# A change to a kernel

A Trainium2 kernel in Tile. Each change is traced through the code before it is run; then its result is given, and at the end why.

## The reference

~~~python
import jax, jax.numpy as jnp
from jax import lax
import numpy as np
D_MODEL = 1024
BATCH = 1
SEQ = 512
DEPTH = 2
CHUNK = 64
Q_BLOCK = 128
N_A_LAYERS = DEPTH // 2
N_B_LAYERS = DEPTH - N_A_LAYERS
CONV_WIDTH = 31
D_FF = 4 * D_MODEL
N_HEADS = 8
QK_NOPE_DIM = 128
QK_ROPE_DIM = 64
QK_HEAD_DIM = QK_NOPE_DIM + QK_ROPE_DIM
V_HEAD_DIM = 128
Q_LORA_RANK = 384
KV_LORA_RANK = 256
ROPE_BASE = 10000.0
RMS_EPS = 1e-6
LN_EPS = 1e-5
kernel_name = "yoco_conformer_conv_mla_hybrid"
def rms_norm(x, g):
    xf = x.astype(jnp.float32)
    y = xf * lax.rsqrt(jnp.mean(xf * xf, axis=-1, keepdims=True) + RMS_EPS)
    return (y * g.astype(jnp.float32)).astype(x.dtype)
def layer_norm(x, g, b):
    xf = x.astype(jnp.float32)
    mu = jnp.mean(xf, axis=-1, keepdims=True)
    xc = xf - mu
    var = jnp.mean(xc * xc, axis=-1, keepdims=True)
    y = xc * lax.rsqrt(var + LN_EPS) * g.astype(jnp.float32) + b.astype(jnp.float32)
    return y.astype(x.dtype)
def rope_tables(seq):
    inv = 1.0 / (ROPE_BASE ** (jnp.arange(0, QK_ROPE_DIM, 2, dtype=jnp.float32) / QK_ROPE_DIM))
    pos = jnp.arange(seq, dtype=jnp.float32)
    ang = pos[:, None] * inv[None, :]
    return jnp.cos(ang), jnp.sin(ang)
def apply_rope(x, cos, sin):
    xf = x.astype(jnp.float32)
    half = QK_ROPE_DIM // 2
    x1, x2 = xf[..., :half], xf[..., half:]
    out = jnp.concatenate([x1 * cos - x2 * sin, x1 * sin + x2 * cos], axis=-1)
    return out.astype(x.dtype)
def conformer_conv(h, w_pw1, b_pw1, w_dw, b_dw, ln_g, ln_b, w_pw2, b_pw2):
    u = h @ w_pw1 + b_pw1
    a, gate = jnp.split(u, 2, axis=-1)
    u = a * jax.nn.sigmoid(gate)
    u = jnp.pad(u, ((0, 0), (CONV_WIDTH - 1, 0), (0, 0)))
    u = lax.conv_general_dilated(u, w_dw[:, None, :], window_strides=(1,), padding='VALID',
                                 dimension_numbers=('NWC', 'WIO', 'NWC'),
                                 feature_group_count=D_MODEL) + b_dw
    u = jax.nn.silu(layer_norm(u, ln_g, ln_b))
    return u @ w_pw2 + b_pw2
def squared_relu_mlp(h, w1, w2):
    return jnp.square(jax.nn.relu(h @ w1)) @ w2
def mla_shared_kv(h, kv_in_g, w_dkv, kv_norm_g, w_kr, w_uk, w_uv, cos, sin):
    b, s, _ = h.shape
    hn = rms_norm(h, kv_in_g)
    c_kv = rms_norm(hn @ w_dkv, kv_norm_g)
    k_rope = apply_rope(hn @ w_kr, cos, sin)
    k_nope = (c_kv @ w_uk).reshape(b, s, N_HEADS, QK_NOPE_DIM)
    v = (c_kv @ w_uv).reshape(b, s, N_HEADS, V_HEAD_DIM)
    return k_nope, k_rope, v
def mla_attention(hn, w_dq, q_norm_g, w_uq, w_o, k_nope, k_rope, v, cos, sin):
    b, s, _ = hn.shape
    q = (rms_norm(hn @ w_dq, q_norm_g) @ w_uq).reshape(b, s, N_HEADS, QK_HEAD_DIM)
    q_nope = q[..., :QK_NOPE_DIM]
    q_rope = apply_rope(q[..., QK_NOPE_DIM:], cos[:, None, :], sin[:, None, :])
    scale = QK_HEAD_DIM ** -0.5
    key_chunk = jnp.arange(s) // CHUNK
    def block(i):
        start = i * Q_BLOCK
        qn = lax.dynamic_slice_in_dim(q_nope, start, Q_BLOCK, axis=1)
        qr = lax.dynamic_slice_in_dim(q_rope, start, Q_BLOCK, axis=1)
        sc = (jnp.einsum('bqhd,bkhd->bhqk', qn, k_nope, preferred_element_type=jnp.float32)
              + jnp.einsum('bqhr,bkr->bhqk', qr, k_rope, preferred_element_type=jnp.float32)) * scale
        q_chunk = (start + jnp.arange(Q_BLOCK)) // CHUNK
        mask = key_chunk[None, :] <= q_chunk[:, None]
        sc = jnp.where(mask[None, None], sc, -jnp.inf)
        p = jax.nn.softmax(sc, axis=-1).astype(v.dtype)
        return jnp.einsum('bhqk,bkhd->bqhd', p, v)
    o = lax.map(block, jnp.arange(s // Q_BLOCK))
    o = jnp.transpose(o, (1, 0, 2, 3, 4)).reshape(b, s, N_HEADS * V_HEAD_DIM)
    return o @ w_o
def setup_inputs(seed: int = 0) -> dict:
    key = jax.random.key(seed)
    ks = jax.random.split(key, 40)
    f32 = jnp.float32
    def nrm(k, shape, fan_in):
        return jax.random.normal(k, shape, f32) * (fan_in ** -0.5)
    def gain(k, shape):
        return 1.0 + 0.1 * jax.random.normal(k, shape, f32)
    def bias(k, shape):
        return 0.02 * jax.random.normal(k, shape, f32)
    D = D_MODEL
    return {
        "x": jax.random.normal(ks[0], (BATCH, SEQ, D), f32),
        "mix_pre_g": gain(ks[1], (DEPTH, D)),
        "mix_post_g": gain(ks[2], (DEPTH, D)),
        "ffn_pre_g": gain(ks[3], (DEPTH, D)),
        "ffn_post_g": gain(ks[4], (DEPTH, D)),
        "w_ff1": nrm(ks[5], (DEPTH, D, D_FF), D),
        "w_ff2": nrm(ks[6], (DEPTH, D_FF, D), D_FF),
        "conv_w_pw1": nrm(ks[7], (N_A_LAYERS, D, 2 * D), D),
        "conv_b_pw1": bias(ks[8], (N_A_LAYERS, 2 * D)),
        "conv_w_dw": nrm(ks[9], (N_A_LAYERS, CONV_WIDTH, D), CONV_WIDTH),
        "conv_b_dw": bias(ks[10], (N_A_LAYERS, D)),
        "conv_ln_g": gain(ks[11], (N_A_LAYERS, D)),
        "conv_ln_b": bias(ks[12], (N_A_LAYERS, D)),
        "conv_w_pw2": nrm(ks[13], (N_A_LAYERS, D, D), D),
        "conv_b_pw2": bias(ks[14], (N_A_LAYERS, D)),
        "mla_w_dq": nrm(ks[15], (N_B_LAYERS, D, Q_LORA_RANK), D),
        "mla_q_norm_g": gain(ks[16], (N_B_LAYERS, Q_LORA_RANK)),
        "mla_w_uq": nrm(ks[17], (N_B_LAYERS, Q_LORA_RANK, N_HEADS * QK_HEAD_DIM), Q_LORA_RANK),
        "mla_w_o": nrm(ks[18], (N_B_LAYERS, N_HEADS * V_HEAD_DIM, D), N_HEADS * V_HEAD_DIM),
        "kv_in_g": gain(ks[19], (D,)),
        "kv_w_dkv": nrm(ks[20], (D, KV_LORA_RANK), D),
        "kv_norm_g": gain(ks[21], (KV_LORA_RANK,)),
        "kv_w_kr": nrm(ks[22], (D, QK_ROPE_DIM), D),
        "kv_w_uk": nrm(ks[23], (KV_LORA_RANK, N_HEADS * QK_NOPE_DIM), KV_LORA_RANK),
        "kv_w_uv": nrm(ks[24], (KV_LORA_RANK, N_HEADS * V_HEAD_DIM), KV_LORA_RANK),
    }
def reference(x, mix_pre_g, mix_post_g, ffn_pre_g, ffn_post_g, w_ff1, w_ff2,
              conv_w_pw1, conv_b_pw1, conv_w_dw, conv_b_dw, conv_ln_g, conv_ln_b,
              conv_w_pw2, conv_b_pw2, mla_w_dq, mla_q_norm_g, mla_w_uq, mla_w_o,
              kv_in_g, kv_w_dkv, kv_norm_g, kv_w_kr, kv_w_uk, kv_w_uv):
    cos, sin = rope_tables(x.shape[1])
    h = x
    k_nope = k_rope = v = None
    for layer in range(DEPTH):
        if layer == N_A_LAYERS:
            k_nope, k_rope, v = mla_shared_kv(h, kv_in_g, kv_w_dkv, kv_norm_g, kv_w_kr,
                                              kv_w_uk, kv_w_uv, cos, sin)
        hn = rms_norm(h, mix_pre_g[layer])
        if layer < N_A_LAYERS:
            a = layer
            m = conformer_conv(hn, conv_w_pw1[a], conv_b_pw1[a], conv_w_dw[a], conv_b_dw[a],
                               conv_ln_g[a], conv_ln_b[a], conv_w_pw2[a], conv_b_pw2[a])
        else:
            bl = layer - N_A_LAYERS
            m = mla_attention(hn, mla_w_dq[bl], mla_q_norm_g[bl], mla_w_uq[bl], mla_w_o[bl],
                              k_nope, k_rope, v, cos, sin)
        h = h + rms_norm(m, mix_post_g[layer])
        f = squared_relu_mlp(rms_norm(h, ffn_pre_g[layer]), w_ff1[layer], w_ff2[layer])
        h = h + rms_norm(f, ffn_post_g[layer])
    return h
_drawn_inputs = setup_inputs
def setup_inputs(seed=0):
    import zlib
    import numpy as np
    out = dict(_drawn_inputs(seed))
    spreads = {}
    factors = {'conv_b_pw1': 2.948, 'conv_ln_b': 2.856, 'mla_q_norm_g': 3.893}
    for name, (base, spread) in spreads.items():
        noise = np.random.default_rng([zlib.crc32(name.encode()), seed]).standard_normal(out[name].shape)
        drawn = base * np.exp(spread * noise) if base else spread * noise
        out[name] = __import__('jax').numpy.asarray(drawn.astype(out[name].dtype))
    for name, factor in factors.items():
        out[name] = (out[name] * factor).astype(out[name].dtype)
    return out
~~~

## The kernel

This version passes the check below. Parts that the changes do not touch are left out, as marked.

~~~python
from contextlib import ExitStack
import concourse.bass as bass
import concourse.tile as tile
from concourse import mybir
from concourse.masks import make_identity
from concourse._compat import with_exitstack
F32 = mybir.dt.float32
F32R = mybir.dt.float32r
AF = mybir.ActivationFunctionType
ALU = mybir.AluOpType
PSUM = bass.MemoryType.PSUM
P = 128
T = 512
D = 1024
KT = D // P
TAPS = 31
PAD = TAPS - 1
NH = 8
RMS_EPS = 1e-6
LN_EPS = 1e-5
NEG = -1.0e30
FULL = (0, T)
HA = (0, T // 2)
HB = (T // 2, T // 2)
VEC = {}
# ... lines 26 to 36 left out
NVEC = _n
PROJECTIONS = {
# ... lines 39 to 50 left out
BLK = {}
_cols, _names = [], []
GAINS = {"dq": "mix_pre1", "dkv": "kvin_g", "kr": "kvin_g"}
def _blk(name, cols=1024):
    BLK[name] = len(_cols)
    _names.append(name)
    _cols.append(cols)
for _c in range(8):
    _blk(("pw1", _c))
# ... lines 60 to 62 left out
def _ff(layer):
    for q in range(4):
        for m in range(8):
            _blk(("ff1", layer, q, m))
        for m in range(8):
            _blk(("ff2", layer, q, m))
# ... lines 69 to 76 left out
        _blk(_key, {"uv": 512, "uqr": 384, "uq": 384, "uk": 256}[_key[0]])
for _m in range(8):
    _blk(("wo", _m))
_ff(1)
NBLK = len(_cols)
CONV = "VGVVTTTT"
R = 4
NJ = 9
GROUPS = P // 32
LN_ORDER = (0, 2, 1, 4, 3, 5, 6, 7)
T_BLOCKS = [c for c in range(KT) if CONV[c] == "T"]
CW_COLS = GROUPS * NJ * R
class View:
    def __init__(self, tile, path=()):
        self.tile, self.path = tile, path
    def _then(self, name, *a, **k):
        return View(self.tile, self.path + ((name, a, k),))
    def __getitem__(self, key):
        return self._then("__getitem__", key)
    def bitcast(self, dt):
        return self._then("bitcast", dt)
    def rearrange(self, pattern, **k):
        return self._then("rearrange", pattern, **k)
    def to_broadcast(self, shape):
        return self._then("to_broadcast", shape)
    def on(self, ap):
        for name, a, k in self.path:
            ap = getattr(ap, name)(*a, **k)
        return ap
class Tag:
    def __init__(self, pool, name, count, shape, fifo):
        self.pool, self.name, self.count, self.shape, self.fifo = pool, name, count, shape, fifo
        self.tiles = []
        self.model = self.make(f"{name}_", F32, 0)
    def make(self, name, dtype, place):
        return self.pool.tile(self.shape, dtype, tag=f"{self.name}{place}", name=name, bufs=1)
class Tile:
    def __init__(self, tag, dtype):
        self.tag, self.n, self.dtype = tag, len(tag.tiles), dtype
        self.users, self.live = [], []
        self.real = None
class Op:
    def __init__(self, n):
        self.n, self.ways = n, []
        self.succs, self.npreds, self.tiles = [], 0, []
    def choose(self, way):
        self.engine, self.method, self.args, self.kwargs, self.cost = way
class Engine:
    def __init__(self, program, name):
        self.program, self.name = program, name
    def __getattr__(self, method):
        return lambda *a, **k: self.program.record((self.name, method, a, k))
ENGINES = ("tensor", "vector", "scalar", "gpsimd", "sync")
SAME = {"tensor": 0.0, "vector": 130.0, "scalar": 130.0, "gpsimd": 100.0, "sync": 0.0}
OTHER = 190.0
FLEX = ("pw2", "uq", "uk", "uv", "uqr", "wo")
WSTEP = 512
TAPS_AFTER = {5: (4,), 7: (5, 6)}
VG = ("vector", "gpsimd")
HOLD, SLACK = -1.0, 1000.0
def _size(ap):
    n = 1
    for _, c in list(ap.ap)[1:]:
        n *= c
    return n
def _box(ap, whole):
    if whole:
        return (0, 1 << 30, 0, 1 << 30)
    dims = list(ap.ap)
    p0, c0 = divmod(ap.offset, dims[0][0])
    return (p0, p0 + dims[0][1], c0, c0 + 1 + sum((n - 1) * s for s, n in dims[1:]))
def _meet(a, b):
    return a[0] < b[1] and b[0] < a[1] and a[2] < b[3] and b[2] < a[3]
class Program:
    def __init__(self, nc):
        self.nc, self.ops = nc, []
        for e in ENGINES:
            setattr(self, e, Engine(self, e))
    def tile(self, tag, dtype=F32):
        t = Tile(tag, dtype)
        tag.tiles.append(t)
        return View(t)
    def model(self, view):
        t = view.tile
        return view.on(t.tag.model if t.dtype == F32 else t.tag.model.bitcast(t.dtype))
    def record(self, *ways):
        op = Op(len(self.ops))
        self.ops.append(op)
        for engine, method, args, kwargs in ways:
            outs, ins = [], []
            for i, a in enumerate(args):
                if isinstance(a, View):
                    (outs if i == 0 else ins).append(a)
            for k, a in kwargs.items():
                if isinstance(a, View):
                    (outs if k in ("out", "accum_out") else ins).append(a)
            aps = [self.model(v) for v in outs], [self.model(v) for v in ins]
            if not op.ways:
                for write, views in ((False, ins), (True, outs)):
                    for view, ap in zip(views, aps[0 if write else 1]):
                        self.touch(op, view.tile, write, _box(ap, ap.tensor.space != bass.MemoryType.SB))
            op.ways.append((engine, method, args, kwargs, self.cost(engine, method, kwargs, *aps)))
        op.choose(op.ways[0])
    def copy(self, out, in_, engines=("scalar", "vector")):
        ways = {
            "scalar": ("scalar", "activation", (out, in_, AF.Copy), {}),
            "vector": ("vector", "tensor_copy", (), {"out": out, "in_": in_}),
            "gpsimd": ("gpsimd", "tensor_copy", (), {"out": out, "in_": in_}),
        }
        self.record(*[ways[e] for e in engines])
    def square(self, out, in_, engines=("scalar", "vector")):
        ways = {"scalar": ("scalar", "activation", (out, in_, AF.Square), {})}
        for e in ("vector", "gpsimd"):
            ways[e] = (e, "tensor_tensor", (), {"out": out, "in0": in_, "in1": in_, "op": ALU.mult})
        self.record(*[ways[e] for e in engines])
    def binary(self, engines, **k):
        self.record(*[(e, "tensor_tensor", (), k) for e in engines])
    def touch(self, op, t, write, box):
        if not t.users or t.users[-1] is not op:
            t.users.append(op)
            op.tiles.append(t)
        keep = []
        for o, w, b in t.live:
            if (w or write) and o is not op and _meet(b, box):
                self.edge(o, op)
                inside = box[0] <= b[0] and b[1] <= box[1] and box[2] <= b[2] and b[3] <= box[3]
                if write and inside:
                    continue
            keep.append((o, w, b))
        keep.append((op, write, box))
        t.live = keep
    def edge(self, a, b):
        if a.succs and a.succs[-1] is b:
            return
        a.succs.append(b)
        b.npreds += 1
    def cost(self, engine, method, kwargs, outs, ins):
        n = max([_size(a) for a in outs + ins] or [1])
        if engine == "tensor":
            n = _size(outs[0])
            if ins[0].dtype == F32R:
                return 2.0 + max(107.0, n / 2.4)
            return 2.0 + max(214.0, n / 0.6)
        few = sum(_size(a) == 1 for a in ins) if n > 8 else 0
        psum = any(a.tensor.space == PSUM for a in outs + ins)
        if engine == "vector":
            wide = [a for a in ins if _size(a) > 1]
            rate = 1.042 if len(wide) > 1 or psum else 0.521
            return 68 + rate * n + 62 * few
        if engine == "scalar":
            if method == "dma_start":
                return 60.0
            few += "accum_out" in kwargs
            return (51 if psum else 94) + 0.833 * n + 93 * few
        if engine == "gpsimd":
            if method == "dma_start":
                return 1040.0
            return 150 + 2.1 * n if len(ins) > 1 else 36 + 0.84 * n
        return 450.0
    def arrival(self, op, end, state):
        if "dma" not in op.method:
            return end
        n = max(_size(self.model(v)) for v in list(op.args) + list(op.kwargs.values()) if isinstance(v, View))
        state[0] = max(state[0], end + 650) + n * 1.42
        return state[0] + 850
    def due(self, start):
        for op in reversed(self.ops):
            late = start[op.n] if op.engine == "tensor" else 1e12
            for s in op.succs + op.slot_succs:
                lat = SAME[op.engine] if s.engine == op.engine else OTHER
                late = min(late, s.due - lat - op.cost - (2000 if op.engine == "sync" else 0))
            op.due = late
            op.rank = op.n if op.engine == "tensor" else late
    def slots(self, tags):
        for op in self.ops:
            op.slot_succs = []
        for tag in tags:
            if not tag.fifo:
                continue
            order = sorted((t for t in tag.tiles if t.users), key=lambda t: t.users[0].n)
            for a, b in zip(order, order[tag.count:]):
                for u in a.users[-2:]:
                    u.slot_succs.append(b.users[0])
    def schedule(self, tags):
        from heapq import heappush, heappop
        for op in self.ops:
            op.left, op.at, op.done, op.held = op.npreds, 0.0, False, 0.0
        for tag in tags:
            tag.order = sorted((t for t in tag.tiles if t.users), key=lambda t: t.users[0].n)
            for i, t in enumerate(tag.order):
                t.rank, t.place, t.remaining, t.end = i, None, len(t.users), 0.0
            tag.free = [(0.0, p) for p in range(tag.count)]
            tag.low, tag.waiting = 0, []
        clock = dict.fromkeys(ENGINES, 0.0)
        future = {e: [] for e in ENGINES}
        avail = {e: [] for e in ENGINES}
        plan = {e: sorted((op for op in self.ops if op.ways[0][0] == e), key=lambda op: op.rank) for e in ENGINES}
        head = dict.fromkeys(ENGINES, 0)
        dma = [0.0]
        start = [0.0] * len(self.ops)
        sequence = []
        def earlier(tag, t):
            while tag.low < len(tag.order) and tag.order[tag.low].place is not None:
                tag.low += 1
            return sum(tag.order[i].place is None for i in range(tag.low, t.rank))
        def later(op, at):
            for way in op.ways:
                heappush(future[way[0]], (at, op.n, op))
        def wake(tag, now):
            for op in tag.waiting:
                later(op, now)
            tag.waiting = []
        def blocked(op, now):
            for t in op.tiles:
                if t.place is not None:
                    continue
                if len(t.tag.free) <= earlier(t.tag, t):
                    t.tag.waiting.append(op)
                    return True
                soon = min(t.tag.free)[0]
                if soon > now:
                    later(op, soon)
                    return True
            return False
        def better(op, e, cost, now):
            for f, _, _, _, c in op.ways:
                if f != e:
                    queue = sum(o.cost for _, _, o in avail[f] if not o.done and o is not op and o.rank < op.rank)
                    done = max(clock[f], now) + queue + c
                    if done < now + cost or (c > cost and done + SLACK < op.rank):
                        return True
            return False
        def urgent(op, e, cost, now):
            if op.held > HOLD:
                return False
            return any(
                at < now + cost - 100 and not o.done and o.rank + SLACK < op.rank for at, _, o in future[e]
            )
        for op in self.ops:
            if not op.left:
                later(op, 0.0)
        while len(sequence) < len(self.ops):
            best = None
            for e in ENGINES:
                if avail[e]:
                    t = clock[e]
                elif future[e]:
                    t = max(clock[e], future[e][0][0])
                else:
                    continue
                if best is None or t < best[0]:
                    best = (t, e)
            if best is None:
                raise RuntimeError("no order")
            now, e = best
            clock[e] = now
            while future[e] and future[e][0][0] <= now:
                _, _, op = heappop(future[e])
                if not op.done:
                    heappush(avail[e], (op.rank, op.n, op))
            op = None
            while avail[e]:
                _, _, o = heappop(avail[e])
                if o.done or blocked(o, now):
                    continue
                way = next(w for w in o.ways if w[0] == e)
                if len(o.ways) > 1 and better(o, e, way[4], now):
                    heappush(future[e], (now + 150, o.n, o))
                    continue
                if e != "tensor" and urgent(o, e, way[4], now):
                    o.held += 150
                    heappush(future[e], (now + 150, o.n, o))
                    continue
                op = o
                break
            if op is None:
                continue
            op.choose(way)
            op.done = True
            for t in op.tiles:
                if t.place is None:
                    t.place = min(t.tag.free)[1]
                    t.tag.free.remove(min(t.tag.free))
                    wake(t.tag, now)
            start[op.n] = now
            sequence.append((op, way))
            end = now + op.cost
            clock[e] = end
            there = self.arrival(op, end, dma)
            for t in op.tiles:
                t.end = max(t.end, there + OTHER)
                t.remaining -= 1
                if not t.remaining:
                    t.tag.free.append((t.end, t.place))
                    wake(t.tag, now)
            for s in op.succs:
                same = len(s.ways) == 1 and s.engine == e
                s.at = max(s.at, there + (SAME[e] if same else OTHER))
                s.left -= 1
                if not s.left:
                    later(s, s.at)
        return max(clock.values()), start, sequence
    def run(self, tags, rounds=8):
        self.slots(tags)
        pace, start = 0.0, [0.0] * len(self.ops)
        for op in self.ops:
            start[op.n] = pace
            if op.engine == "tensor":
                pace += op.cost
        best = None
        for _ in range(rounds):
            self.due(start)
            span, start, sequence = self.schedule(tags)
            if best is None or span < best[0]:
                self.start = start
                best = span, sequence, {t: t.place for tag in tags for t in tag.tiles}
        span, sequence, places = best
        self.span = span
        def real(a):
            if not isinstance(a, View):
                return a
            t = a.tile
            if t.real is None:
                t.real = t.tag.make(f"{t.tag.name}{t.n}", t.dtype, places[t])
            return a.on(t.real)
        for op, way in sequence:
            op.choose(way)
            self.issue(op, [real(a) for a in op.args], {k: real(a) for k, a in op.kwargs.items()})
    def issue(self, op, args, kwargs):
        return getattr(getattr(self.nc, op.engine), op.method)(*args, **kwargs)
@with_exitstack
def trunk(ctx: ExitStack, tc: tile.TileContext, xT, wts, vec, rope, cw, out):
    pool = ctx.enter_context(tc.tile_pool(name="sb", bufs=1))
    psum = ctx.enter_context(tc.tile_pool(name="ps", bufs=1, space=PSUM))
    dram = ctx.enter_context(tc.tile_pool(name="dram", bufs=1, space=bass.MemoryType.DRAM))
    nc = Program(tc.nc)
    tags = []
    def tag(name, n, shape, where=pool, fifo=False):
        tags.append(Tag(where, name, n, shape, fifo))
        return tags[-1]
    def one(name, shape):
        return nc.tile(tag(name, 1, shape))
    RAW = tag("raw", 3, [P, D], fifo=True)
    WH = tag("wh", 6, [P, D], fifo=True)
    WL = tag("wl", 6, [P, D], fifo=True)
    BIG = tag("big", 49, [P, T])
    TMP = tag("tmp", 8, [P, T])
    PR = tag("pr", 2, [P, T])
    MM = tag("mm", 6, [P, T], psum, fifo=True)
    BC = tag("bc", 2, [P, T], psum, fifo=True)
    STAT = tag("stat", 8, [P, 24])
    def big(dt=F32):
        return nc.tile(BIG, dt)
    def pair():
        return big(F32R), big(F32R)
    def tmp():
        return nc.tile(TMP)
    vt = one("vt", [P, NVEC])
    n = VEC["mix_pre0"] + KT
    nc.sync.dma_start(out=vt[:, :n], in_=vec[:, :n])
    nc.sync.dma_start(out=vt[:, n:], in_=vec[:, n:])
    warm = one("warm", [P, 1])
    nc.gpsimd.memset(warm, 0.0)
    nc.scalar.activation(warm, warm, AF.Copy)
    def v(name, j):
        o = VEC[name] + j
        return vt[:, o : o + 1]
    h = [one(f"h{k}", [P, T]) for k in range(KT)]
    for k in range(KT):
        nc.sync.dma_start(out=h[k], in_=xT[k])
    ident = one("ident", [P, P])
    nc.gpsimd.memset(ident, 0.0)
    nc.gpsimd.affine_select(
        out=ident, in_=ident, compare_op=ALU.not_equal, fill=1.0, base=0, pattern=[[-1, P]], channel_multiplier=1
    )
    cols = {}
    for dim in (D, 384, 256):
        cols[dim] = one(f"col{dim}", [P, 1])
        nc.gpsimd.memset(cols[dim], 1.0 / dim)
    meanmat = one("meanmat", [P, P])
    nc.gpsimd.memset(meanmat, 4.0 / D)
    blocks = {}
    def weight(key):
        while BLK[key] not in blocks:
            i = len(blocks)
            n = _cols[i]
            raw, hi, lo = nc.tile(RAW), nc.tile(WH, F32R), nc.tile(WL, F32R)
            step = 256 if i == 0 else n
            for o in range(0, n, step):
                nc.sync.dma_start(out=raw[:, o : o + step], in_=wts[i, :, o : o + step])
            if _names[i][0] in GAINS:
                for k in range(KT):
                    split_scaled(raw, v(GAINS[_names[i][0]], k), k * P, P, (hi, lo))
            else:
                step = 256 if i == 0 else min(n, WSTEP)
                for o in range(0, n, step):
                    split(raw, slice(o, o + step), (hi, lo), engines=VG if _names[i][0] in FLEX else VG[:1])
            blocks[i] = hi, lo
        return blocks[BLK[key]]
    def products(key, X, t0, n, nk=KT):
        hi, lo = weight(key)
        pt = nc.tile(MM)
        for k in range(nk):
            xh, xl = X[k]
            ks = slice(k * P, (k + 1) * P)
            for j, (a, b) in enumerate(((hi, xh), (hi, xl), (lo, xh))):
                nc.tensor.matmul(
                    pt[:, :n], lhsT=a[:, ks], rhs=b[:, t0 : t0 + n],
                    start=(k == 0 and j == 0), stop=(k == nk - 1 and j == 2),
                )
        return pt
    def split(src, s, dst, d=None, engines=("vector",)):
        d = s if d is None else d
        nc.scalar.activation(dst[0][:, d], src[:, s], AF.Copy)
        nc.binary(engines, out=dst[1][:, d], in0=src[:, s], in1=dst[0][:, d].bitcast(F32), op=ALU.subtract)
    def split_scaled(src, g, t0, n, dst):
        hi, lo = dst
        s = slice(t0, t0 + n)
        nc.scalar.activation(hi[:, s], src[:, s], AF.Copy, scale=g)
        nc.vector.scalar_tensor_tensor(
            out=lo[:, s], in0=src[:, s], scalar=g, in1=hi[:, s].bitcast(F32),
            op0=ALU.mult, op1=ALU.subtract,
        )
    def add_square(acc, src, s, first, eng):
        if first:
            nc.scalar.activation(acc[:, s], src[:, s], AF.Square)
        else:
            sq = tmp()
            nc.scalar.activation(sq[:, s], src[:, s], AF.Square)
            eng.tensor_tensor(out=acc[:, s], in0=acc[:, s], in1=sq[:, s], op=ALU.add)
    def rsqrt_tiny(st, var, nb):
        y, a = (st[:, 4 * j : 4 * j + nb] for j in (1, 2))
        I32 = mybir.dt.int32
        nc.vector.tensor_scalar(
            out=y.bitcast(I32), in0=var.bitcast(I32), scalar1=-0.5, scalar2=float(0x5F3759DF), op0=ALU.mult, op1=ALU.add
        )
        for _ in range(3):
            nc.vector.tensor_tensor(out=a, in0=y, in1=y, op=ALU.mult)
            nc.vector.scalar_tensor_tensor(out=a, in0=a, scalar=-0.5, in1=var, op0=ALU.mult, op1=ALU.mult)
            nc.vector.scalar_tensor_tensor(out=y, in0=a, scalar=1.5, in1=y, op0=ALU.add, op1=ALU.mult)
        return y
    def spread(r, t0, n, dst):
        bc = nc.tile(BC)
        for b in range(n // P):
            nc.tensor.matmul(
                bc[:, b * P : (b + 1) * P], lhsT=r[:, b : b + 1].to_broadcast([P, P]), rhs=ident, start=True, stop=True
            )
        nc.scalar.activation(dst[:, t0 : t0 + n], bc[:, :n], AF.Copy)
        return bc
    def sums(sm, o, src, t0, n, dim):
        for b in range(n // P):
            nc.tensor.matmul(
                sm[:, o + b : o + b + 1], lhsT=src[:, t0 + b * P : t0 + (b + 1) * P], rhs=cols[dim],
                start=True, stop=True,
            )
    def rsqrt_bc(acc, t0, n, dim, eps, dst):
        nb = n // P
        sm = nc.tile(BC)
        sums(sm, 0, acc, t0, n, dim)
        st = nc.tile(STAT)
        var = st[:, :nb]
        nc.vector.tensor_scalar(out=var, in0=sm[:, :nb], scalar1=eps, scalar2=None, op0=ALU.add)
        r = rsqrt_tiny(st, var, nb)
        spread(r, t0, n, dst)
        return r
    def residual(F, rho, g, t0, n):
        s = slice(t0, t0 + n)
        for m in range(KT):
            t = tmp()
            nc.vector.scalar_tensor_tensor(
                out=t[:, s], in0=F[m][:, s], scalar=v(g, m), in1=rho[:, s], op0=ALU.mult, op1=ALU.mult
            )
            nc.gpsimd.tensor_tensor(out=h[m][:, s], in0=h[m][:, s], in1=t[:, s], op=ALU.add)
            yield m
    def prenorm(X, g, acc, t0, n, m):
        if g is None:
            split(h[m], slice(t0, t0 + n), X[m])
        else:
            split_scaled(h[m], v(g, m), t0, n, X[m])
        add_square(acc, h[m], slice(t0, t0 + n), m == 0, nc.vector)
    def feed_forward(layer, X, r, F):
        for q in range(4):
            H = [pair() for _ in range(8)]
# ... lines 560 to 562 left out
            for m, (t0, n) in order:
# ... lines 564 to 566 left out
                nc.vector.scalar_tensor_tensor(
                    out=z[:, s], in0=pt[:, :n], scalar=0.0, in1=r[:, s], op0=ALU.max, op1=ALU.mult
                )
                nc.scalar.activation(H[m][0][:, s], z[:, s], AF.Square)
                zz = tmp()
                nc.gpsimd.tensor_tensor(out=zz[:, s], in0=z[:, s], in1=z[:, s], op=ALU.mult)
                nc.vector.tensor_tensor(
                    out=H[m][1][:, s], in0=zz[:, s], in1=H[m][0][:, s].bitcast(F32), op=ALU.subtract
# ... lines 575 to 587 left out
    def post_norm_groups(gen, F, rho_dst, on_half):
        acc = big()
        seen = {HA: 0, HB: 0}
        for m, (t0, n) in gen:
            add_square(acc, F[m], slice(t0, t0 + n), m == 0, nc.gpsimd if m < 6 else nc.vector)
            for t in (HA, HB):
                if (t0, n) == FULL or (t0, n) == t:
                    seen[t] += 1
                    if seen[t] == KT:
                        rsqrt_bc(acc, t[0], t[1], D, RMS_EPS, rho_dst)
                        on_half(t)
    X = [pair() for _ in range(KT)]
# ... lines 600 to 602 left out
    for k in range(KT):
        add_square(acc, h[k], slice(0, T), k == 0, nc.gpsimd)
    CO = [None] * KT
    UU = [one(f"uu{j}", [P, GROUPS, T // R + 8]) for j in range(3)]
    for uu in UU:
        nc.gpsimd.memset(uu[:, :, :8], 0.0)
    delta = one("delta", [P, 32])
    nc.gpsimd.tensor_tensor(out=delta, in0=ident[:, 0:32], in1=ident[:, 32:64], op=ALU.add)
    for j in (2, 3):
        nc.gpsimd.tensor_tensor(out=delta, in0=delta, in1=ident[:, 32 * j : 32 * j + 32], op=ALU.add)
    cwt = one("cwt", [P, len(T_BLOCKS), CW_COLS])
    nc.sync.dma_start(out=cwt, in_=cw)
    M = T // R
    DEALT = tag("dealt", 2, [P, R, M], dram)
    def w_dw(c, d):
        return v("w_dw", c * TAPS + PAD - d)
    def taps_vector(c, u):
        a0, a1 = big(), big()
        nc.scalar.activation(a0, u, AF.Identity, scale=w_dw(c, 0), bias=v("b_dw", c))
        nc.gpsimd.memset(a1[:, 0:1], 0.0)
        nc.scalar.activation(a1[:, 1:], u[:, : T - 1], AF.Copy, scale=w_dw(c, 1))
        for d in range(2, TAPS):
            a = (a0, a1)[d % 2]
            nc.vector.scalar_tensor_tensor(
                out=a[:, d:], in0=u[:, : T - d], scalar=w_dw(c, d), in1=a[:, d:], op0=ALU.mult, op1=ALU.add
            )
        CO[c] = a0
        nc.vector.tensor_tensor(out=a0, in0=a0, in1=a1, op=ALU.add)
    def taps_gpsimd(c, u):
        CO[c] = big()
        nc.scalar.activation(CO[c], u, AF.Identity, scale=w_dw(c, 0), bias=v("b_dw", c))
        for d in range(1, TAPS):
            pr = nc.tile(PR)
            nc.scalar.activation(pr[:, d:], u[:, : T - d], AF.Copy, scale=w_dw(c, d))
            nc.gpsimd.tensor_tensor(out=CO[c][:, d:], in0=CO[c][:, d:], in1=pr[:, d:], op=ALU.add)
    toeplitz = {}
    def build_toeplitz(n):
        toeplitz[n] = [big() for _ in range(GROUPS * NJ // 4)]
        for q, w in enumerate(toeplitz[n]):
            nc.gpsimd.tensor_tensor(
                out=w.rearrange("p (a b) -> p a b", b=32),
                in0=delta[:, None, :].to_broadcast([P, 16, 32]),
                in1=cwt[:, n, 16 * q : 16 * q + 16, None].to_broadcast([P, 16, 32]),
                op=ALU.mult,
            )
    def deal_tokens(c, up):
        uu = UU[T_BLOCKS.index(c) % 3]
        dr = nc.tile(DEALT)
        nc.sync.dma_start(out=dr.rearrange("p r m -> p (r m)"), in_=up)
        for r in range(R):
            nc.sync.dma_start(
                out=uu[32 * r : 32 * r + 32, :, 8:], in_=dr[:, r, :].rearrange("(g c) m -> c g m", g=GROUPS)
            )
    def taps_tensor(c, K=None):
# ... lines 657 to 660 left out
        pts = [nc.tile(MM) for _ in range(2 if K is None else 4)]
        for g in range(GROUPS):
            pt, o = pts[g % len(pts)], g * M
            for j in range(NJ):
                q = g * NJ + j
                nc.tensor.matmul(
                    pt[:, o : o + M],
                    lhsT=toeplitz[n][q // 4][:, (q % 4) * P : (q % 4 + 1) * P],
# ... lines 669 to 671 left out
        for g in range(GROUPS):
            for r in range(R):
                rows = slice(32 * r, 32 * r + 32)
                dst = dealt[32 * g : 32 * g + 32, r, :]
                src, bias = pts[g % len(pts)][rows, g * M : (g + 1) * M], v("b_dw_t", c * GROUPS + g)[rows]
                if K is None:
                    nc.scalar.activation(dst, src, AF.Identity, bias=bias)
                else:
# ... lines 680 to 685 left out
    for c in range(KT):
        pa, pg = (products(("pw1", j), X, 0, T) for j in (c, 8 + c))
        for j in TAPS_AFTER.get(c, ()):
            taps_tensor(j)
            n = T_BLOCKS.index(j) + 2
            if n < len(T_BLOCKS):
                build_toeplitz(n)
        if c == 0:
# ... lines 694 to 714 left out
        if c == LN_ORDER[1] + 3:
            Kp = nc.tile(BC)
            for j in LN_ORDER[:2]:
                nc.tensor.matmul(Kp, lhsT=meanmat, rhs=CO[j], start=(j == LN_ORDER[0]), stop=(j == LN_ORDER[1]))
            K = big()
            nc.scalar.activation(K, Kp, AF.Copy)
    acc, last = big(), LN_ORDER[-1]
    sm = nc.tile(BC)
    xs = None
    for n, c in enumerate(LN_ORDER[:-1]):
        nc.vector.tensor_tensor(out=CO[c], in0=CO[c], in1=K, op=ALU.subtract)
        add_square(acc, CO[c], slice(0, T), n == 0, nc.gpsimd)
        if n == 2:
            xs = CO[c]
        elif n > 2:
            xt = big()
            nc.gpsimd.tensor_tensor(out=xt, in0=xs, in1=CO[c], op=ALU.add)
            xs = xt
    taps_tensor(last, K)
    sq = tmp()
    nc.scalar.activation(sq, CO[last], AF.Square)
    parts = [(o, a, b) for o, a in ((0, xs), (4, acc), (0, CO[last]), (4, sq)) for b in range(4)]
    for n, (o, a, b) in enumerate(parts):
        nc.tensor.matmul(
            sm[:, o + b : o + b + 1], lhsT=a[:, b * P : (b + 1) * P], rhs=cols[D],
            start=(n == 0), stop=(n == len(parts) - 1),
        )
    st = nc.tile(STAT)
# ... lines 743 to 750 left out
    Y = [pair() for _ in range(KT)]
# ... lines 752 to 761 left out
    def skewed(name, X):
        for m in range(4):
            yield m, FULL, products((name, m), X, 0, T)
        for t in (HA, HB):
            for m in range(4, 8):
                yield m, t, products((name, m), X, *t)
    def pw2(MF):
        for m, (t0, n), pt in skewed("pw2", Y):
            nc.scalar.activation(MF[m][:, t0 : t0 + n], pt[:, :n], AF.Identity, bias=v("b_pw2", m))
            yield m, (t0, n)
    def mixer_out(layer, gen):
        MF = [big() for _ in range(KT)]
        rho, accn, rn = big(), big(), big()
        Xn = [pair() for _ in range(KT)]
        def on_half(t):
            for m in residual(MF, rho, f"mix_post{layer}", *t):
                prenorm(Xn, f"ffn_pre{layer}", accn, *t, m)
            rsqrt_bc(accn, *t, D, RMS_EPS, rn)
        post_norm_groups(gen(MF), MF, rho, on_half)
        return Xn, rn
    Xn, rn = mixer_out(0, pw2)
    F = [big() for _ in range(KT)]
    rho, accn, r1 = big(), big(), big()
    XH = [pair() for _ in range(KT)]
    r1t = {}
    def on_half(t):
        for m in residual(F, rho, "ffn_post0", *t):
            prenorm(XH, None, accn, *t, m)
        r1t[t] = rsqrt_bc(accn, *t, D, RMS_EPS, r1)
    post_norm_groups(feed_forward(0, Xn, rn, F), F, rho, on_half)
    CKV = [pair() for _ in range(2)]
    CQ = [pair() for _ in range(3)]
    KR = pair()
    def latent(name, g, dst, t, dim):
# ... lines 796 to 799 left out
        raw = []
        for m in range(len(dst)):
            pt = products((name, m), XH, t0, n)
            a = big()
            nc.scalar.activation(a[:, s], pt[:, :n], AF.Copy)
            add_square(acc, a, s, m == 0, nc.vector)
            raw.append(a)
        sm = nc.tile(BC)
        sums(sm, 0, acc, t0, n, dim)
        st = nc.tile(STAT)
# ... lines 810 to 825 left out
    nc.sync.dma_start(out=rope_s, in_=rope[:, 1, :])
    nc.gpsimd.memset(mask, 0.0)
    nc.gpsimd.memset(mask[0:64, T - 64 :], NEG)
    def rotate(pt, n, s, r=None):
        a, b = big(), big()
        for j in (0, 64):
            for x, y in ((j, j + 32), (j + 32, j)):
                nc.scalar.activation(b[x : x + 32, s], pt[y : y + 32, :n], AF.Copy)
        nc.vector.tensor_tensor(out=a[:, s], in0=pt[:, :n], in1=rope_c[:, s], op=ALU.mult)
        nc.gpsimd.tensor_tensor(out=b[:, s], in0=b[:, s], in1=rope_s[:, s], op=ALU.mult)
        nc.gpsimd.tensor_tensor(out=a[:, s], in0=a[:, s], in1=b[:, s], op=ALU.add)
        if r is not None:
            nc.gpsimd.tensor_tensor(out=a[:, s], in0=a[:, s], in1=r[:, s], op=ALU.mult)
        return a
    for t in (HA, HB):
# ... lines 841 to 844 left out
    O = [pair() for _ in range(KT)]
    scale = float(192**-0.5)
    ALL = slice(0, T)
    V, QR, KN, QN, PN = {}, {}, {}, {}, {}
    def values(pr):
        hi, lo = weight(("uv", pr))
        V[pr] = [pair() for _ in range(2)]
        for tb in range(4):
            pt = nc.tile(MM)
            ts = slice(tb * P, (tb + 1) * P)
            for k in range(2):
                ws = slice(k * 256, (k + 1) * 256)
                for j, (a, b) in enumerate(((CKV[k][0], hi), (CKV[k][0], lo), (CKV[k][1], hi))):
                    nc.tensor.matmul(
                        pt[:, :256], lhsT=a[:, ts], rhs=b[:, ws],
                        start=(k == 0 and j == 0), stop=(k == 1 and j == 2),
                    )
            split(pt, slice(0, 256), V[pr][tb // 2], slice(256 * (tb % 2), 256 * (tb % 2) + 256))
    def rotary(pr):
        a = rotate(products(("uqr", pr), CQ, 0, T, nk=3), T, ALL)
        for j in range(2):
            q = QR[2 * pr + j] = big(F32R)
            mine, other = slice(64 * j, 64 * j + 64), slice(64 - 64 * j, 128 - 64 * j)
            nc.scalar.activation(q[mine], a[mine], AF.Copy)
            nc.binary(VG, out=q[other], in0=a[mine], in1=q[mine].bitcast(F32), op=ALU.subtract)
    def keys(hd):
        KN[hd] = pair()
        split(products(("uk", hd), CKV, 0, T, nk=2), ALL, KN[hd])
    def queries(hd):
        QN[hd] = pair()
        split(products(("uq", hd), CQ, 0, T, nk=3), ALL, QN[hd])
    def scores(hd, half):
# ... lines 877 to 879 left out
        for i in (2 * half, 2 * half + 1):
# ... lines 881 to 883 left out
            sc = nc.tile(MM)
            seq = [(qn[a][:, qs], kn[b][:, ks]) for a, b in ((0, 0), (0, 1), (1, 0))]
            seq += [(qr[:, qs], KR[0][:, ks]), (qr[rs, qs], KR[1][rs, ks])]
            for j, (a, b) in enumerate(seq):
                nc.tensor.matmul(sc[:, ks], lhsT=a, rhs=b, start=(j == 0), stop=(j == len(seq) - 1))
            st = nc.tile(STAT)
            S = big()
            nc.vector.tensor_tensor_reduce(
                out=S[:, ks], in0=sc[:, ks], in1=mask[:, T - nkey :], scale=-scale, scalar=-NEG,
                op0=ALU.add, op1=ALU.min, accum_out=st[:, 0:1],
            )
            nc.scalar.activation(S[:, ks], S[:, ks], AF.Exp, scale=-1.0, bias=st[:, 0:1], accum_out=st[:, 2:3])
            nc.vector.reciprocal(out=st[:, 3:4], in_=st[:, 2:3])
            nc.vector.tensor_scalar(out=S[:, ks], in0=S[:, ks], scalar1=st[:, 3:4], scalar2=None, op0=ALU.mult)
            PN[hd, half].append(S)
    def transposed(hd, half):
        Pn = PN.pop((hd, half))
        PT = []
        for jj in range(half + 1):
            tr = nc.tile(BC)
            o = 0
            for j in (2 * jj, 2 * jj + 1):
                for i2 in range(2):
                    if j <= 2 * half + i2:
                        nc.tensor.transpose(tr[:, o : o + P], Pn[i2][:, j * P : (j + 1) * P], ident)
                        o += P
            PT.append(pair())
            split(tr, slice(0, o), PT[jj])
        return PT
    def attend(hd, half, PT):
        po = nc.tile(MM)
        seq = []
        for j in range(2 * half + 2):
# ... lines 917 to 920 left out
            for a, b in ((0, 0), (0, 1), (1, 0)):
                seq.append((out_s, V[hd // 2][j // 2][a][:, vo : vo + P], PT[j // 2][b][:, in_s]))
        seq = seq[:1] + seq[-3:] + seq[1:-3]
        for n, (out_s, a, b) in enumerate(seq):
            nc.tensor.matmul(po[:, out_s], lhsT=a, rhs=b, start=(n == 0), stop=(n == len(seq) - 1))
        split(po, slice(0, 256), O[hd], slice(half * 256, half * 256 + 256))
    def project(u):
        for kind, n in PROJECTIONS.get(u, ()):
            {"uqr": rotary, "uv": values, "uk": keys, "uq": queries}[kind](n)
# ... lines 930 to 933 left out
    for n, unit in enumerate(units):
        PT = transposed(*unit)
        project(n)
        if n + 2 < len(units):
            scores(*units[n + 2])
        attend(*unit, PT)
    def wo(MF):
        for m, (t0, n), pt in skewed("wo", O):
            nc.scalar.activation(MF[m][:, t0 : t0 + n], pt[:, :n], AF.Copy)
            yield m, (t0, n)
    Xn, rn = mixer_out(1, wo)
    F = [big() for _ in range(KT)]
    rho = big()
    def finish(t):
        s = slice(t[0], t[0] + t[1])
        for m in residual(F, rho, "ffn_post1", *t):
            nc.sync.dma_start(out=out[m, :, s], in_=h[m][:, s])
# ... lines 951 to 953 left out
def _tiles(w, cols):
    import numpy as np
    w = w[:, cols]
    k = w.shape[0] // P
    return np.ascontiguousarray(w.reshape(k, P, -1).transpose(1, 0, 2)).reshape(P, -1)
def _layout(i):
    import numpy as np
    wts = np.zeros((NBLK, P, 1024), np.float32)
    def put(key, *parts):
        a = np.concatenate(parts, axis=1)
        wts[BLK[key], :, : a.shape[1]] = a
    def m128(m):
        return slice(m * P, (m + 1) * P)
# ... lines 967 to 990 left out
    def vput(name, a):
        a = np.asarray(a).reshape(-1, P).T
        vec[:, VEC[name] : VEC[name] + a.shape[1]] = a
# ... lines 994 to 1003 left out
    vec[:, VEC["b_dw_t"] :] = np.tile(i["conv_b_dw"][0].reshape(-1, 32).T, (R, 1))
# ... lines 1005 to 1016 left out
    )
    cw = np.zeros((R, 32, len(T_BLOCKS), GROUPS, NJ, R), np.float32)
    w_dw = i["conv_w_dw"][0]
    for n, c in enumerate(T_BLOCKS):
# ... lines 1021 to 1029 left out
    return {
        "xT": xT, "wts": wts, "vec": vec, "rope": np.ascontiguousarray(rope),
        "cw": cw.reshape(P, len(T_BLOCKS), CW_COLS),
    }
def kernel(**inputs):
    import numpy as np
    import concourse.bacc as bacc
    from concourse.bass_utils import run_bass_kernel_spmd
    arrays = _layout({k: np.asarray(a) for k, a in inputs.items()})
    nc = bacc.Bacc("TRN2", target_bir_lowering=False, num_devices=1)
    args = [
        nc.dram_tensor(n, a.shape, mybir.dt.from_np(a.dtype), kind="ExternalInput").ap()
        for n, a in arrays.items()
    ]
    o = nc.dram_tensor("out", (KT, P, T), F32, kind="ExternalOutput").ap()
    with tile.TileContext(nc) as tc:
        trunk(tc, *args, o)
    r = run_bass_kernel_spmd(nc, [arrays], core_ids=[0])
    return np.ascontiguousarray(r.results[0]["out"].reshape(D, T).T).reshape(1, T, D)
~~~

## The check

Each version is built for the chip and then run in the instruction-level simulator with its race detector on. The run must end, and the outputs must be finite and agree with the reference within bounds. A version can fail by a data race, a semaphore race, a deadlock, NaN or inf, wrong values, a read of memory that it has not written, or a refusal by the build. The simulator fills memory that was never written with NaN and refuses most reads of bytes that still belong to an earlier tile. Tile gives a tile its slot at its first write; tiles of one tag take their slots in the order in which the code first writes them, while other ready work may be reordered; a deadlock over slots is found when the kernel is built.

## Change 1, to the kernel above

~~~diff
--- before.py
+++ after.py
@@ -120,6 +120,7 @@
         self.n, self.ways = n, []
         self.succs, self.npreds, self.tiles = [], 0, []
     def choose(self, way):
+        self.way = way
         self.engine, self.method, self.args, self.kwargs, self.cost = way
 class Engine:
     def __init__(self, program, name):
@@ -129,6 +130,7 @@
 ENGINES = ("tensor", "vector", "scalar", "gpsimd", "sync")
 SAME = {"tensor": 0.0, "vector": 130.0, "scalar": 130.0, "gpsimd": 100.0, "sync": 0.0}
 OTHER = 190.0
+FILL = 216.0
 FLEX = ("pw2", "uq", "uk", "uv", "uqr", "wo")
 WSTEP = 512
 TAPS_AFTER = {5: (4,), 7: (5, 6)}
@@ -149,7 +151,7 @@
     return a[0] < b[1] and b[0] < a[1] and a[2] < b[3] and b[2] < a[3]
 class Program:
     def __init__(self, nc):
-        self.nc, self.ops = nc, []
+        self.nc, self.ops, self.filler = nc, [], None
         for e in ENGINES:
             setattr(self, e, Engine(self, e))
     def tile(self, tag, dtype=F32):
@@ -177,6 +179,7 @@
                         self.touch(op, view.tile, write, _box(ap, ap.tensor.space != bass.MemoryType.SB))
             op.ways.append((engine, method, args, kwargs, self.cost(engine, method, kwargs, *aps)))
         op.choose(op.ways[0])
+        return op
     def copy(self, out, in_, engines=("scalar", "vector")):
         ways = {
             "scalar": ("scalar", "activation", (out, in_, AF.Copy), {}),
@@ -256,7 +259,8 @@
             order = sorted((t for t in tag.tiles if t.users), key=lambda t: t.users[0].n)
             for a, b in zip(order, order[tag.count:]):
                 for u in a.users[-2:]:
-                    u.slot_succs.append(b.users[0])
+                    if u.n < b.users[0].n:
+                        u.slot_succs.append(b.users[0])
     def schedule(self, tags):
         from heapq import heappush, heappop
         for op in self.ops:
@@ -329,7 +333,7 @@
             if best is None:
                 raise RuntimeError("no order")
             now, e = best
-            clock[e] = now
+            last, clock[e] = clock[e], now
             while future[e] and future[e][0][0] <= now:
                 _, _, op = heappop(future[e])
                 if not op.done:
@@ -353,14 +357,21 @@
                 continue
             op.choose(way)
             op.done = True
+            if e == "tensor" and self.filler and now - last > 2 * FILL:
+                t = op.args[0].tile
+                if t.place is None:
+                    since = max(last, min(t.tag.free)[0], self.filler[0].end + OTHER)
+                    for _ in range(int((now - since - 60) / FILL)):
+                        way = ("tensor", "matmul", (View(t)[:, :P],), self.filler[1])
+                        sequence.append((None, way))
             for t in op.tiles:
                 if t.place is None:
                     t.place = min(t.tag.free)[1]
                     t.tag.free.remove(min(t.tag.free))
                     wake(t.tag, now)
             start[op.n] = now
-            sequence.append((op, way))
-            end = now + op.cost
+            sequence.append((op, op.way))
+            end = op.end = now + op.cost
             clock[e] = end
             there = self.arrival(op, end, dma)
             for t in op.tiles:
@@ -399,11 +410,13 @@
             if t.real is None:
                 t.real = t.tag.make(f"{t.tag.name}{t.n}", t.dtype, places[t])
             return a.on(t.real)
-        for op, way in sequence:
-            op.choose(way)
-            self.issue(op, [real(a) for a in op.args], {k: real(a) for k, a in op.kwargs.items()})
-    def issue(self, op, args, kwargs):
-        return getattr(getattr(self.nc, op.engine), op.method)(*args, **kwargs)
+        for op, (engine, method, args, kwargs, *_) in sequence:
+            self.issue(
+                op, getattr(getattr(self.nc, engine), method),
+                [real(a) for a in args], {k: real(a) for k, a in kwargs.items()},
+            )
+    def issue(self, op, f, args, kwargs):
+        return f(*args, **kwargs)
 @with_exitstack
 def trunk(ctx: ExitStack, tc: tile.TileContext, xT, wts, vec, rope, cw, out):
     pool = ctx.enter_context(tc.tile_pool(name="sb", bufs=1))
@@ -446,9 +459,10 @@
         nc.sync.dma_start(out=h[k], in_=xT[k])
     ident = one("ident", [P, P])
     nc.gpsimd.memset(ident, 0.0)
-    nc.gpsimd.affine_select(
+    done = nc.gpsimd.affine_select(
         out=ident, in_=ident, compare_op=ALU.not_equal, fill=1.0, base=0, pattern=[[-1, P]], channel_multiplier=1
     )
+    nc.filler = done, {"lhsT": ident, "rhs": ident, "start": True, "stop": True}
     cols = {}
     for dim in (D, 384, 256):
         cols[dim] = one(f"col{dim}", [P, 1])
~~~

### Trace

**Step 1. The hunks, in order.**
- `choose` also stores `self.way`.
- `FILL = 216.0` is a new constant.
- `Program.__init__` adds `self.filler = None`.
- `record` returns the op.
- `slots` appends a slot successor only if `u.n < b.users[0].n`.
- `schedule` saves the old clock in `last`.
- After `op.choose(way)` a block may append `(None, way)` matmuls into `View(t)[:, :P]`, with t an unplaced tile of tag mm or bc.
- The entry becomes `(op, op.way)`, and `op.end` is set.
- `run` unpacks the way tuple, and `issue` takes a callable.
- `trunk` keeps the affine_select op and sets `nc.filler` with `ident` as both operands.

No tag, pool or shape changes, and no semaphore is hand-written.

**Step 2. Are the Python names sound?** `way` is rebound inside the filler loop to a 4-tuple. `op.choose(way)` ran before it and stored the 5-tuple in `op.way`, and `sequence.append((op, op.way))` uses that one. The unpack `(engine, method, args, kwargs, *_)` accepts both lengths. `range(int(...))` of a negative number is empty. The loop variable `op` may be None, and `issue` does not touch it. `nc.filler` is set on the Program, because `nc = Program(tc.nc)`. Each printed tensor call passes its output first and positionally: `matmul(pt[:, :n], ...)`, `matmul(Kp, ...)`, `transpose(tr[...], ...)`, so `op.args[0].tile` exists. All names resolve.

**Step 3. Can `self.filler[0].end` be read before it is set?** `end` exists only once affine_select has been scheduled in round one. The first tensor op has last = 0 and an unplaced MM tile, so the attribute is read there. Its operands need DMA data: 450 issue + 650 + transfer + 850, so at least 1950 ns. On gpsimd the ops ready without DMA are memsets: warm 37, ident 143, three cols 37 each, meanmat 143, three uu with n = 32 at 63 each, mask 466 and about 412 for its part, and three a1 37 each. That comes to roughly 1.6 µs at most, even if all of them rank ahead. `urgent` returns False at once since held = 0 > HOLD = -1, so nothing holds them. `affine_select` (143) becomes ready 100 ns after ident's memset, and gpsimd would be free for it by about 1.6 µs. The tensor op further needs an activation after the DMA, plus vt and h[0], which queue on the same sync engine. So `end` is set first. In later rounds the attribute already exists.

**Step 4. Is ident written before a filler reads it?** In time, a filler needs `since >= filler[0].end + OTHER`, and affine_select is already in `sequence` by step 3. So the emitted code has memset, affine_select, then fillers. Tile tracks the read of ident after that write and emits the semaphore. ident has its own tag with count 1, so no other tile takes its bytes. Fillers late in the kernel merely extend its accessor list.

**Step 5. Which slot does the filler write, and who else holds it?** At the filler, t.place is None. Right after it the code takes `min(t.tag.free)[1]`, and `run` uses `places[t]` for both filler and op, through one `t.real`. First trip: the first pw1 product, say mm place 0, never used; fillers write it freely. Middle trip: a conv product whose mm place was left by an earlier tile. That place enters `free` only when `t.remaining` reached 0, so each user of the old tile is in the sequence already. The filler becomes the new tile's first write, Tile gives the slot there, and it must wait for the old tile's release, readers included. Last trip: a `spread` or `sums` bc tile in `rsqrt_bc`, called just before `finish`, the same pattern. The old readers on scalar or vector are ordered before the filler by that release, so no bank collision with them opens up.

**Step 6. Can the earlier first write deadlock?** Every tag is made with `bufs=1` per place. The filler needs the predecessor's release, whose accessors precede it in code, plus ident. The next tile in that place comes later in code. All dependencies point backwards in code order, and the fillers stand directly before the op that would have taken the slot. If Tile moves a filler earlier on the tensor queue, it still waits only on older instructions. No cycle forms.

**Step 7. Do the filler's values or bits leak?** The filler writes columns 0..127 with start and stop True, which sets those bits. Is op the program-first user of t? `_box` returns the whole range for PSUM, so writers of one PSUM tile are chained in program order, and the first in sequence is the first recorded. Then:
- `products`: start at k = 0, j = 0 clears the bank bits and overwrites.
- `spread`, `sums`: every matmul has start True.
- LayerNorm `parts`: n = 0 has start True, clearing the whole 2 KiB bank over all four quadrants, so columns 1..7 overwrite on their first write although the filler had set their bits.
- `attend`: n = 0 starts.
- `scores`: j = 0 starts on `sc[:, ks]`.
- transposes never accumulate onto the filler.

The Trainium skill's PSUM page gives this rule: first_mm clears bits for the bank and quadrants written, then later matmuls overwrite where the bit is clear. The flags in `taps_tensor` are left out. Its tiles already reuse banks whose bits earlier matmuls set, so stale bits are not a new state for them.

**Step 8. Do stray filler values get read?** In `rsqrt_bc` the read is `sm[:, :nb]` with nb 2 or 4, all written by `sums`. `bc[:, :n]`, `pt[:, :n]`, and `tr` over `slice(0, o)` read just what their groups wrote. Identity values are finite anyway.

**Step 9. Filler and real op are neighbours on tensor. Ordered?** Both write one bank from TensorE. The Trainium skill's TensorE page says MATMULs start and complete in program order; the exception for two writes to one bank, on the PSUM page, is different row tiles. The filler has K = 128 and M = 128. The first op on each printed tile is also full height: the first score product uses qn and kn, and the K = 64 product comes last in `seq`. The write-after-write is in order.

**Step 10. Operand legality.** ident is fp32 [128,128] in SBUF for both lhsT and rhs; the output is fp32, 128 columns inside one bank. `spread` already uses ident as fp32 rhs. Nothing grows in SBUF, and PSUM stays 6 + 2 banks.

**Step 11. The `slots` filter and `RuntimeError("no order")`.** Dropping backward slot edges only alters `due` and ranks. Could other ranks starve allocation? `blocked` demands `len(free) > earlier(...)`, so every earlier unplaced tile keeps a reserved place whatever the ranks. A different order can come out, but Tile derives its dependencies from the emitted code, and `edge` constraints keep program order among conflicting ops.

**Step 12. Weighing.** No fault found on the printed lines. The riskiest access is the filler's early write to a recycled PSUM bank. It is closed by `t.place` coming from `free`, filled only after the last user, together with Tile's slot wait. The bits are closed by `start=(n == 0)` in the multi-column groups. Some risk remains in unseen start flags and in the timing argument of step 3. The forecast is a pass.

Verdict before the run: it passes the check (chance of passing: 88 in 100).

### Result

The version produced NaN or inf.

~~~text
output 0 (1, 512, 1024): relative error nan (under 2e-2 is asked for); farthest at (0, 0, 256): nan for -1.0609955787658691; 458752 of 524288 elements are not finite
~~~

## Trying a fix

The message counts 458752 of 524288 elements as not finite and places the farthest at (0, 0, 256), the first column of `h[2]`. One store in `finish` moves 128 columns by 256 tokens, 32768 elements, so 458752 is exactly 14 of the 16 stores; only m = 0 and 1 of `HA` appear to have arrived. `schedule` loops `while len(sequence) < len(self.ops)`. The new `sequence.append((None, way))` lengthens `sequence` too, so each filler makes the loop stop one real op early. The last ops, output stores among them, are never issued, and `out` keeps its NaN fill. A repair must count real ops only; a counter at the real append does so without scanning. The same block reads `self.filler[0].end`, which is stale in rounds two to eight, so a filler could precede `affine_select`; requiring `done`, reset each round, closes that.

~~~diff
--- before.py
+++ after.py
@@ -320,5 +320,6 @@
             if not op.left:
                 later(op, 0.0)
-        while len(sequence) < len(self.ops):
+        left = len(self.ops)
+        while left:
             best = None
             for e in ENGINES:
@@ -358,5 +359,5 @@
             op.choose(way)
             op.done = True
-            if e == "tensor" and self.filler and now - last > 2 * FILL:
+            if e == "tensor" and self.filler and self.filler[0].done and now - last > 2 * FILL:
                 t = op.args[0].tile
                 if t.place is None:
@@ -372,4 +373,5 @@
             start[op.n] = now
             sequence.append((op, op.way))
+            left -= 1
             end = op.end = now + op.cost
             clock[e] = end
~~~

`left` falls once per real op, so the loop ends only when all ops, the 16 stores included, are in `sequence`; fillers no longer count. The `done` test puts `affine_select` before any filler in every round. Complete rounds may choose another order and place fillers in later gaps, where a left-out start flag or a slot wait could still fail. Emission stays in dependency order and each filler takes a place whose users are all issued, so a pass is likely. Chance of passing: 90 in 100.

The patched version passed the check.

The run confirms that counting real ops cures the fault; the version was not run on a chip. The `and self.filler[0].done` hunk was never tested alone, so its need is not proven. The printed lines also do not bear out the fear that a filler could precede `affine_select` in rounds two to eight. The gpsimd work that is ready without DMA ends before any tensor op can start, in whatever order it is ranked, so `end` has been set anew by the time it is read. The patch adds no waits and keeps the fillers. One place remains to mend: a poll that picks nothing still runs `clock[e] = now`, so `last` can understate the idle gap and leave fillers out.

## Why change 1 failed

The rule comes from the code: the loop bound counts real ops, so only real ops may advance it. Before the change each append to `sequence` went with exactly one `op.done = True`, so its length was a sound count. A chip would be harmed too: the stores are absent from the program, so those output bytes would hold whatever was there before (not run).

The trace in hindsight. No step visited `while len(sequence) < len(self.ops):`. Step 2 followed `way` and the appended entries for names and tuple lengths. Steps 4 to 9 then assumed that fillers are added to an otherwise complete program. One trip with k fillers shows otherwise: `len(sequence)` rises by k + 1 while one op becomes done. The loop condition is unchanged context, but it is printed in the kernel, and asking who else reads `sequence` would have reached it.

Step 12 placed the remaining risk in unseen start flags and in the timing of step 3; neither was the cause.

Step 3 ends with "In later rounds the attribute already exists". That alone would not show that `affine_select` is in this round's `sequence`, which step 4 needs, since the old value stays until the op is scheduled again. The time bound earlier in step 3 does show it on the printed lines: it depends neither on the ranks nor on the round.

Step 3 also has a wrong number. `mask[0:64, T - 64 :]` has 64 columns by `_size`, so its memset costs about 36 + 54 = 90 ns, not 412. The listed sum becomes about 1.3 µs, and the step's conclusion stands. The PSUM steps describe code that the patched version keeps, and it passed.

To carry over. When a change appends a new kind of entry to a list in a kernel's own scheduler, check each reader of that list's length, loop bounds above all, including lines that the diff leaves unchanged.
